# A change to a kernel

A Trainium2 kernel in Tile for eight cores. Each change is traced through the code before it is run; then its result is given, and at the end why.

## The inputs

From the reference program:

~~~python
D_MODEL = 1024
BATCH = 1
SEQ = 256
DEPTH = 1
DEC_BATCH = 1
DEC_SEQ = 256
PAST_LEN = 128
N_HEADS_GLA = 4
DV_GLA = D_MODEL // N_HEADS_GLA
DK_GLA = DV_GLA // 2
GLA_LOWRANK = 16
GLA_TAU = 16.0
N_HEADS_ML = 4
DV_ML = D_MODEL // N_HEADS_ML
DK_ML = DV_ML // 2
CONV_W = 3
D_FF = 2816
CHUNK = 64
EPS = 1e-6
GLA_QK = N_HEADS_GLA * DK_GLA
GLA_V = N_HEADS_GLA * DV_GLA
ML_QK = N_HEADS_ML * DK_ML
ML_V = N_HEADS_ML * DV_ML
IN_SIZES = (GLA_QK, GLA_QK, GLA_V, GLA_V, 2 * GLA_LOWRANK, 2 * ML_QK, ML_V, ML_V, 4 * N_HEADS_ML, D_MODEL, D_MODEL)
IN_OFFSETS = tuple(int(o) for o in np.cumsum(IN_SIZES)[:-1])
D_IN = int(sum(IN_SIZES))
kernel_name = "hybrid_gla_mlstm_macaron_encoder"
_drawn_inputs = setup_float32
def setup_float32(seed: int = 0) -> dict:
    key = jax.random.key(0)
    ks = jax.random.split(key, 24)
    f32 = jnp.float32
    def nrm(k, shape, scale):
        return jax.random.normal(k, shape, f32) * scale
    def gain(k, shape):
        return 1.0 + 0.02 * jax.random.normal(k, shape, f32)
    forget_bias = jnp.concatenate([jnp.zeros((N_HEADS_ML,), f32), jnp.linspace(3.0, 6.0, N_HEADS_ML, dtype=f32)])
    if_base = jnp.tile(forget_bias, 2)
    return {
        "x_prompt": jax.random.normal(ks[0], (BATCH, SEQ, D_MODEL), f32),
        "x_sample": jax.random.normal(ks[1], (DEC_BATCH, DEC_SEQ, D_MODEL), f32),
        "g_ffn1": gain(ks[2], (DEPTH, D_MODEL)),
        "w_ffn1_in": nrm(ks[3], (DEPTH, D_MODEL, 2 * D_FF), D_MODEL ** -0.5),
        "w_ffn1_out": nrm(ks[4], (DEPTH, D_FF, D_MODEL), D_FF ** -0.5),
        "g_mix": gain(ks[5], (DEPTH, D_MODEL)),
        "w_in": nrm(ks[6], (DEPTH, D_MODEL, D_IN), D_MODEL ** -0.5),
        "gla_w2_fwd": nrm(ks[7], (DEPTH, GLA_LOWRANK, GLA_QK), GLA_LOWRANK ** -0.5),
        "gla_b2_fwd": nrm(ks[8], (DEPTH, GLA_QK), 0.1),
        "gla_w2_bwd": nrm(ks[9], (DEPTH, GLA_LOWRANK, GLA_QK), GLA_LOWRANK ** -0.5),
        "gla_b2_bwd": nrm(ks[10], (DEPTH, GLA_QK), 0.1),
        "gla_norm": gain(ks[11], (DEPTH, GLA_V)),
        "ml_conv_w": nrm(ks[12], (DEPTH, CONV_W, 2 * ML_QK), CONV_W ** -0.5),
        "ml_conv_b": nrm(ks[13], (DEPTH, 2 * ML_QK), 0.02),
        "ml_b_if": if_base + nrm(ks[14], (DEPTH, 4 * N_HEADS_ML), 0.1),
        "ml_norm": gain(ks[15], (DEPTH, ML_V)),
        "w_out": nrm(ks[16], (DEPTH, D_MODEL, D_MODEL), D_MODEL ** -0.5),
        "g_ffn2": gain(ks[17], (DEPTH, D_MODEL)),
        "w_ffn2_in": nrm(ks[18], (DEPTH, D_MODEL, 2 * D_FF), D_MODEL ** -0.5),
        "w_ffn2_out": nrm(ks[19], (DEPTH, D_FF, D_MODEL), D_FF ** -0.5),
        "g_final": gain(ks[20], (D_MODEL,)),
    }
def setup_float32(seed=0):
    import zlib
    import numpy as np
    out = dict(_drawn_inputs(seed))
    spreads = {}
    factors = {'g_ffn1': 5.495,
     'g_mix': 3.398,
     'gla_b2_fwd': 6.998,
     'gla_w2_bwd': 2.803,
     'gla_b2_bwd': 6.272,
     'gla_norm': 81.543,
     'ml_conv_b': 64.0,
     'ml_norm': 200.0,
     'g_ffn2': 36.57,
     'g_final': 25.829}
    for name, (base, spread) in spreads.items():
        noise = np.random.default_rng([zlib.crc32(name.encode()), seed]).standard_normal(out[name].shape)
        drawn = base * np.exp(spread * noise) if base else spread * noise
        out[name] = jnp.asarray(drawn.astype(out[name].dtype))
    for name, factor in factors.items():
        out[name] = (out[name] * factor).astype(out[name].dtype)
    return out
def setup_inputs():
    return {k: jnp.asarray(v).astype(jnp.bfloat16) for k, v in setup_float32(0).items()}
~~~

## The kernel

This version passes the check below. Parts that the changes do not touch are left out, as marked.

~~~python
import math
import numpy as np
import concourse.bass as bass
from concourse import mybir
BF = mybir.dt.bfloat16
F32 = mybir.dt.float32
U8 = mybir.dt.uint8
A = mybir.AluOpType
AF = mybir.ActivationFunctionType
ET = mybir.EngineType
AX = mybir.AxisListType.X
RG = [list(range(8))]
EPS = 1e-6
DK = 128
NEG = -1.0e30
KAPPA = 0.25 * DK ** -0.5
def input_shard_spec():
    eight = ("core_a", "core_b", "hbm")
    return {
        "w_ffn1_out": (None, eight, None),
        "w_ffn2_out": (None, eight, None),
    }
def const_tables():
    t = np.zeros((128, 136), np.float32)
    t[:, 0:128] = np.eye(128)
    c = t[:, 128:]
    c[65, 0] = -1.0
    c[3, 1] = -1.0
    c[67, 1] = 1.0
    c[32, 2] = 1.0
    c[65, 2] = 1.0
    c[34, 3] = 1.0
    c[67, 3] = -1.0
    c[3, 3] = 1.0
    c[:, 4] = EPS * DK
    c[:, 5] = EPS
    c[:, 6] = -0.5
    g = np.zeros((37, 3, 128), np.float32)
    for t4 in range(4):
        for base in (0, 32, 64):
            g[32 + t4, 2, base + t4] = 1.0
    return t, g
def kernel(tc, ins, outs):
    nc = tc.nc
    with tc.sbuf_pool(name="sb", bufs=1) as sb, tc.sbuf_pool(name="wk", bufs=2) as wk, \
            tc.psum_pool(name="ps", bufs=8) as psp, \
            tc.manual_schedule(engines={ET.PE, ET.Activation, ET.DVE, ET.Pool, ET.SP}):
        Body(tc, nc, ins, outs, sb, wk, psp).run()
class Body:
    def __init__(self, tc, nc, ins, outs, sb, wk, psp):
        self.tc, self.nc, self.ins, self.outs, self.sb, self.wk, self.psp = tc, nc, ins, outs, sb, wk, psp
    def run(self):
        tc, nc, ins, outs = self.tc, self.nc, self.ins, self.outs
        sb, wk, psp = self.sb, self.wk, self.psp
        V, S, G, PE = nc.vector, nc.scalar, nc.gpsimd, nc.tensor
        def T(shape, dt, name, tag=None):
            tag = tag or {"u20": "u10", "u21": "u11", "rB20": "rB10", "rB21": "rB11", "la0": "x00", "la1": "x01", "pre": "hT10", "cv": "hT11", "part210": "part1", "part211": "pm0", "bc0": "sr", "qk10": "a1", "x2f": "x00"}.get(name, name)
            return sb.tile(shape, dt, name=name, tag=tag)
        def W(shape, dt, name, tag=None):
            tag = tag or {"yout0": "junk", "yout1": "tnh1"}.get(name, name)
            return wk.tile(shape, dt, name=name, tag=tag)
        def P(shape, dt=F32):
            return psp.tile(shape, dt, name="ps")
        tabf, tabg = const_tables()
        wz = T([128, 256], BF, "wz")
        V.memset(wz[:], 0.0)
        onr = T([128, 130], BF, "onr")
        V.memset(onr[:], 1.0)
        ones = onr
        cf = T([128, 136], F32, "cf")
        g1r = T([8, 128], BF, "g1r")
        nc.scalar.dma_start(out=g1r[:], in_=ins["g_ffn1"][0].rearrange("(k p) -> k p", p=128))
        ident = T([128, 128], BF, "ident")
        G.memset(ident[:], 0.0)
        G.affine_select(out=ident[:], in_=ident[:], pattern=[[-1, 128]], compare_op=A.not_equal, fill=1.0, base=0, channel_multiplier=1)
        dummy = T([128, 1], F32, "dummy")
        S.activation(dummy[:], wz[:, 0:1], AF.Silu)
        nc.scalar.dma_start(out=cf[:], in_=nc.inline_tensor(tabf, name="k27_tabf")[:])
        def warm(n):
            p = P([128, 256])
            for _ in range(n):
                PE.matmul(p[:], lhsT=wz[:, 0:128], rhs=wz[:], start=True, stop=True)
        vhead = nc.vector.partition_id() // 2
        xs_in = [ins["x_prompt"][0], ins["x_sample"][0]]
        chain = []
        def after(d, inst):
            tc.add_manual_dep(d.ins, inst.ins.name, mybir.DependencyInfo(mybir.DependencyClass.Sync, mybir.DependencyReason.DATA), reason="pace loads")
        def load(out, in_, paced=False, gate=None):
            d = nc.sync.dma_start(out=out, in_=in_)
            if gate is not None:
                after(d, gate)
            if paced and len(chain) >= 2:
                after(d, chain[-2])
            if paced:
                chain.append(d)
            return d
        xt = {}
        def load_x(ch, s):
            xt[ch, s] = T([128, 1024], BF, f"x{ch}{s}")
            load(xt[ch, s][:], xs_in[s][ch * 128:(ch + 1) * 128, :])
        def load_wi(n, paced):
            wi = T([128, 8, 2, 384], BF, f"wi{n}", "wi")
            G.memset(wi[:, :, :, 352:384], 0.0)
            wv = ins[f"w_ffn{n}_in"][0].rearrange("(k p) f -> p k f", p=128)
            for kk in range(0, 8, 4):
                for j in range(2):
                    load(wi[:, kk:kk + 4, j, 0:352], wv[:, kk:kk + 4, bass.ds(pid * 352 + j * 2816, 352)], paced)
            return wi
        def load_wo(n, paced):
            wo = T([128, 3, 1024], BF, f"wo{n}", "wo")
            wov = ins[f"w_ffn{n}_out"][0]
            load(wo[:, 0:2, :], wov[0:256, :].rearrange("(k p) f -> p k f", p=128), paced)
            load(wo[0:96, 2, :], wov[256:352, :], paced)
            return wo
        load_x(0, 0)
        load_x(0, 1)
        pid = nc.sync.partition_id()
        head = pid // 2
        wi1 = load_wi(1, False)
        load_x(1, 0)
        wo1 = load_wo(1, False)
        load_x(1, 1)
        xsl = T([128, 2, 2, 128], BF, "xsl")
        for s in range(2):
            load(xsl[:, :, s, :], xs_in[s].rearrange("(c p) d -> p c d", p=128)[:, :, bass.ds(pid * 128, 128)])
        wv = ins["w_in"][0].rearrange("(k p) f -> p k f", p=128)
        wqk = T([128, 8, 512], BF, "wqk")
        def load_wqk(j):
            off = (0, 512, 3104, 3616)[j]
            load(wqk[:, :, j * 128:(j + 1) * 128], wv[:, :, bass.ds(head * 128 + off, 128)], True)
        wtm = T([128, 8, 1536], BF, "wtm")
        def load_wtm(j, gate=None):
            off = (1024, 4128, 2048, 6192, 5152, 7216)[j]
            load(wtm[:, :, j * 256:(j + 1) * 256], wv[:, :, bass.ds(head * 256 + off, 256)], True, gate)
        load_wqk(0)
        wlr = T([128, 8, 48], BF, "wlr")
        load(wlr[:, :, 0:32], wv[:, :, 3072:3104])
        load(wlr[:, :, 32:48], wv[:, :, 6176:6192])
        gsl = T([128, 2], BF, "gsl")
        load_wqk(1)
        for j, v in enumerate((ins["g_mix"][:, :], ins["g_ffn2"][:, :])):
            load(gsl[:, j:j + 1], v[:, bass.ds(pid * 128, 128)].rearrange("o p -> p o"))
        load_wqk(2)
        gcf = T([37, 384], F32, "gcf")
        load(gcf[:], nc.inline_tensor(tabg.reshape(37, 384), name="k27_tabg")[:])
        w2s = T([37, 3, 128], BF, "w2s")
        V.memset(w2s[:], 0.0)
        load(w2s[0:16, 0, :], ins["gla_w2_fwd"][0][:, bass.ds(head * 128, 128)])
        load(w2s[16:32, 1, :], ins["gla_w2_bwd"][0][:, bass.ds(head * 128, 128)])
        load_wqk(3)
        load(w2s[36:37, 0, :], ins["gla_b2_fwd"][:, bass.ds(head * 128, 128)])
        load(w2s[36:37, 1, :], ins["gla_b2_bwd"][:, bass.ds(head * 128, 128)])
        bv = ins["ml_b_if"][:].rearrange("o (t h) -> o t h", t=4)[:, :, bass.ds(head, 1)].rearrange("o t h -> o (t h)")
        for base in (0, 32, 64):
            load(w2s[36:37, 2, base:base + 4], bv)
        load_wtm(0)
        cwb = T([128, 2, 4], BF, "cwb")
        for j in range(2):
            load(cwb[:, j, 0:3], ins["ml_conv_w"][0][:, bass.ds(head * 128 + j * 512, 128)].rearrange("w p -> p w"))
        load(cwb[:, :, 3], ins["ml_conv_b"][0].rearrange("(j q) -> q j", j=2)[bass.ds(head * 128, 128), :])
        load_wtm(1)
        gnB = T([128, 256], BF, "gnB")
        load(gnB[:], ins["gla_norm"][:, bass.ds(head * 256, 256)].to_broadcast([128, 256]))
        mnB = T([128, 256], BF, "mnB")
        load(mnB[:], ins["ml_norm"][:, bass.ds(head * 256, 256)].to_broadcast([128, 256]))
        identf = cf[:, 0:128]
        selF = cf[0:68, 128:130]
        mh = cf[:, 134:135]
        rs = {(n, ch): T([128, 8, 128 if n == 2 else 256], BF, f"rs{n}{ch}") for n in (1, 2, 3) for ch in range(2) if (n, ch) != (3, 1)}
        ag = {(n, ch): T([128, 8, 128 if n == 1 else 256], BF, f"ag{n}{ch}") for n in (1, 2, 3) for ch in range(2) if (n, ch) not in ((2, 0), (3, 1))}
        sg = {(n, ch): T([128, 8, 1 if n == 1 else 2], F32, f"sg{n}{ch}") for n in (1, 2, 3) for ch in range(2) if (n, ch) != (3, 1)}
        for s in range(2):
            rs[3, 1, s] = T([128, 8, 128], BF, f"rs31{s}")
            ag[2, 0, s] = T([128, 8, 128], BF, f"ag20{s}")
            ag[3, 1, s] = T([128, 8, 128], BF, f"ag31{s}")
            sg[3, 1, s] = T([128, 8, 1], F32, f"sg31{s}")
        bufs = [t[:] for t in (*rs.values(), *ag.values(), *sg.values())]
        with tc.collective(replica_groups=RG, shared_outs=bufs, sems=22) as cc:
            sem_iter = iter(cc.sems)
            def a2a(dst, src):
                sem = next(sem_iter)
                inc = cc.remote_dma_broadcast_einops(dst[:], src, remote_sem=sem, rearrange="R p S f -> S p R f")
                cc.wait_inc(sem, inc, acquire=[dst[:]])
            def gather(dst, src):
                sem = next(sem_iter)
                inc = cc.remote_dma_broadcast_einops(dst[:], src, remote_sem=sem, repeat="R p f -> S p R f")
                cc.wait_inc(sem, inc, acquire=[dst[:]])
            def rsqrt_mean(out, src, n, shape):
                tmp = W(shape, F32, f"rm{shape[1]}")
                V.tensor_scalar(out=tmp[:], in0=src, scalar1=1.0 / n, scalar2=EPS, op0=A.mult, op1=A.add)
                G.tensor_tensor(out=out, in0=tmp[:], in1=mh.to_broadcast(shape), op=A.pow)
            def row_scale(out, cols, n, eng=None):
                p = P([128, n * 128])
                for s in range(n):
                    PE.matmul(p[:, s * 128:(s + 1) * 128], lhsT=cols[:, s:s + 1].to_broadcast([128, 128]), rhs=identf, start=True, stop=True)
                if eng is V:
                    V.tensor_copy(out, p[:])
                else:
                    S.copy(out, p[:])
            def total_rstd(out, sgt, n):
                t = W([128, 2], F32, "sgs")
                V.tensor_reduce(out=t[:, 0:n], in_=sgt[:].rearrange("p r n -> p n r"), op=A.add, axis=AX)
                G.tensor_tensor(out=out, in0=t[:, 0:n], in1=mh.to_broadcast([128, n]), op=A.pow)
            MM = (128, 128, 96)
            def ffn_ps():
                return [P([128, 3, 128]), P([128, 3, 128])]
            def ffn_in(ps, hT, wi, khs=(0, 1), js=(0, 1)):
                for kh in khs:
                    for j in js:
                        for m in range(3):
                            for k in range(4 * kh, 4 * kh + 4):
                                PE.matmul(ps[j][:, m, :], lhsT=wi[:, k, j, m * 128:(m + 1) * 128], rhs=hT(k), start=(k == 0 and m == 0), stop=(k == 7 and m == 2))
            def ffn_act(ps, rB, u, s):
                sl = slice(s * 128, s * 128 + 128)
                a1 = W([128, 3, 128], F32, "a1")
                si = W([128, 3, 128], F32, "si")
                V.tensor_tensor(out=a1[:], in0=ps[0][:], in1=rB[:, sl].unsqueeze(1).to_broadcast([128, 3, 128]), op=A.mult)
                S.activation(si[:], a1[:], AF.Silu)
                return lambda: V.tensor_tensor(out=u[:, :, sl], in0=ps[1][:], in1=si[:], op=A.mult)
            def ffn_out_T(u, wo, part, rB, qs=(0, 1, 2, 3)):
                for q in qs:
                    p = P([128, 2, 256])
                    for j in range(2):
                        m = q * 2 + j
                        for k in range(3):
                            PE.matmul(p[:, j, :], lhsT=wo[0:MM[k], k, m * 128:(m + 1) * 128], rhs=u[0:MM[k], k, :], start=(k == 0), stop=(k == 2))
                    last = V.scalar_tensor_tensor(out=part[:, q * 2:q * 2 + 2, :], in0=p[:], scalar=0.5, in1=rB[:].unsqueeze(1).to_broadcast([128, 2, 256]), op0=A.mult, op1=A.mult)
                return last
            def ffn_out_tok(u, wo, s, r, dst):
                for hf in range(2):
                    p = P([128, 4, 128])
                    for k in range(3):
                        PE.matmul(p[:], lhsT=u[0:MM[k], k, s * 128:(s + 1) * 128], rhs=wo[0:MM[k], k, hf * 512:(hf + 1) * 512], start=(k == 0), stop=(k == 2))
                    if hf == 0:
                        S.mul(out=dst(hf), in_=p[:], mul=r)
                    else:
                        V.tensor_scalar(out=dst(hf), in0=p[:], scalar1=r, scalar2=None, op0=A.mult)
            warm(11)
            g1 = T([128, 8], F32, "g1")
            hT1, rc1, rB1 = {}, {}, {}
            ssx = {}
            def x_square(ch, s):
                if s == 0:
                    rc1[ch] = T([128, 2], F32, f"rc1{ch}")
                    ssx[ch] = W([128, 2], F32, "ss")
                junk = W([128, 1024], BF, "junk")
                S.activation(junk[:], xt[ch, s][:], AF.Square, accum_out=ssx[ch][:, s:s + 1])
            def x_transpose(ch, s):
                if s == 0:
                    h = T([128, 8, 2, 128], BF, f"hT1{ch}")
                    hT1[ch] = h
                ps = []
                for kh in range(2):
                    p = P([128, 4, 128], BF)
                    for k in range(4):
                        PE.transpose(p[:, k, :], xt[ch, s][:, (kh * 4 + k) * 128:(kh * 4 + k + 1) * 128], ident[:])
                    ps.append(p)
                return ps
            def x_evac_v(ch, s, kh, p):
                V.tensor_tensor(out=hT1[ch][:, kh * 4:kh * 4 + 4, s, :], in0=p[:], in1=g1[:, kh * 4:kh * 4 + 4].unsqueeze(2).to_broadcast([128, 4, 128]), op=A.mult)
            def x_evac_s(ch, s, kh, p):
                for k in range(4):
                    S.mul(out=hT1[ch][:, kh * 4 + k, s, :], in_=p[:, k, :], mul=g1[:, kh * 4 + k:kh * 4 + k + 1])
            def hv(ch, s):
                return lambda k: hT1[ch][:, k, s, :]
            def make_rB1(ch):
                rB1[ch] = T([128, 256], F32, f"rB1{ch}")
                row_scale(rB1[ch][:], rc1[ch], 2)
            pg = P([128, 8], BF)
            PE.transpose(pg[:], g1r[:], ident[0:8, 0:8])
            V.tensor_copy(g1[:], pg[:])
            x0 = x_transpose(0, 0)
            x_square(0, 0)
            x1 = x_transpose(0, 1)
            warm(4)
            x_evac_v(0, 0, 0, x0[0])
            x_evac_s(0, 0, 1, x0[1])
            x_evac_v(0, 1, 0, x1[0])
            x_evac_v(0, 1, 1, x1[1])
            x_square(0, 1)
            rsqrt_mean(rc1[0][:], ssx[0][:], 1024, [128, 2])
            upf = T([128, 128], F32, "upf")
            lof = T([128, 128], F32, "lof")
            mF = T([128, 256], F32, "mF")
# ... lines 285 to 304 left out
            make_rB1(0)
            uA = T([128, 3, 256], BF, "u10")
            rest = []
            for q in range(2):
                ffn_in(psA[q], hv(0, q), wi1, (1,), (0,))
                rest.append(ffn_act(psA[q], rB1[0], uA, q))
            for q in range(2):
                ffn_in(psA[q], hv(0, q), wi1, (1,), (1,))
                rest[q]()
            x0 = x_transpose(1, 0)
            x_square(1, 0)
            x_evac_v(1, 0, 0, x0[0])
            x_evac_s(1, 0, 1, x0[1])
            partA = T([128, 8, 256], BF, "part10", "part0")
            ffn_out_T(uA, wo1, partA, rB1[0], (0, 1, 2))
            x1 = x_transpose(1, 1)
            x_evac_v(1, 1, 0, x1[0])
            ffn_out_T(uA, wo1, partA, rB1[0], (3,))
            a2a(rs[1, 0], partA[:])
            x_square(1, 1)
            rsqrt_mean(rc1[1][:], ssx[1][:], 1024, [128, 2])
            x_evac_v(1, 1, 1, x1[1])
            w2x = T([72, 3, 128], F32, "w2x")
            G.memset(w2x[:], 0.0)
            G.tensor_add(w2x[0:37].rearrange("p a b -> p (a b)"), w2s[:].rearrange("p a b -> p (a b)"), gcf[:])
            maskF = T([128, 128], U8, "maskF")
            maskB = T([128, 128], U8, "maskB")
# ... lines 332 to 360 left out
            psB = [ffn_ps(), ffn_ps()]
            uB = T([128, 3, 256], BF, "u11")
            ffn_in(psB[0], hv(1, 0), wi1, (0, 1), (0,))
            make_rB1(1)
# ... lines 365 to 371 left out
            x1f = T([128, 2, 256], F32, "x1f")
            def sum_slots(slots, last=None, first=None):
                p = P([128, 256])
                slots = list(slots) + ([last] if last is not None else [])
# ... lines 376 to 380 left out
            def send_sumsq(n, ch, sq, gathered):
                pc_ = P([128, 2])
                for s in range(2):
                    PE.matmul(pc_[:, s:s + 1], lhsT=sq[:, s * 128:(s + 1) * 128], rhs=ones[:, 0:1], start=True, stop=True)
                if gathered:
                    ssb = T([128, 2], F32, f"ssb{n}{ch}")
                    done = V.tensor_scalar(out=ssb[:], in0=pc_[:], scalar1=1.0 / 1024, scalar2=EPS / 8, op0=A.mult, op1=A.add)
                    gather(sg[n, ch], ssb[:])
                else:
                    ssb = T([128, 4, 2], F32, f"ssb{n}{ch}")
                    done = V.tensor_scalar(out=ssb[:], in0=pc_[:].unsqueeze(1).to_broadcast([128, 4, 2]), scalar1=1.0 / 1024, scalar2=EPS / 8, op0=A.mult, op1=A.add)
                    a2a(sg[n, ch], ssb[:].rearrange("p a (b o) -> p (a b) o", o=1))
                return done
# ... lines 394 to 430 left out
            Q = T([128, 2, 256], BF, "Q")
            K = T([128, 2, 256], BF, "K")
# ... lines 433 to 435 left out
            rB2, rc2, rh2 = {}, {}, {}
            def stats_rB2(ch):
                rc2[ch] = T([128, 2], F32, f"rc2{ch}")
                total_rstd(rc2[ch][:], sg[2, ch], 2)
                rh2[ch] = T([128, 2], F32, f"rh2{ch}")
                V.tensor_scalar(out=rh2[ch][:], in0=rc2[ch][:], scalar1=0.5, scalar2=None, op0=A.mult)
# ... lines 442 to 444 left out
            def proj_lr(ch):
                plr[ch] = P([72, 128])
                for k in range(8):
                    PE.matmul(plr[ch][:], lhsT=wlr2[:, k, :], rhs=ag[1, ch][:, k, :], start=(k == 0), stop=(k == 7))
            def proj_qk(ch, js):
                for j in js:
                    if (ch, j // 2) not in pqk:
                        pqk[ch, j // 2] = P([128, 2, 128])
                    for k in range(8):
                        PE.matmul(pqk[ch, j // 2][:, j % 2, :], lhsT=wqk[:, k, j * 128:(j + 1) * 128], rhs=ag[1, ch][:, k, :], start=(k == 0), stop=(k == 7))
# ... lines 455 to 457 left out
            def row_rstd(ch):
                rB[ch] = T([128, 128], F32, f"rB{ch}")
                row_scale(rB[ch][:], rT[ch], 1, V)
                rh[ch] = T([128, 1], F32, f"rh{ch}")
                V.tensor_scalar(out=rh[ch][:], in0=rT[ch][:], scalar1=0.5, scalar2=None, op0=A.mult)
                V.tensor_mul(lrx[ch][0:36, :], plr[ch][0:36, :], rB[ch][0:36, :])
            def proj_tm(ch, j, k0=0, k1=8):
                xa = ag[1, ch]
                if k0 == 0:
                    pt[ch, j] = P([128, 512])
                for k in range(k0, k1):
                    PE.matmul(pt[ch, j][:], lhsT=xa[:, k, :], rhs=wtm[:, k, j * 512:(j + 1) * 512], start=(k == 0), stop=(k == 7))
            pz, la, bc = {}, {}, {}
            def decay_mm(ch):
                pg_ = P([128, 128])
                PE.matmul(pg_[:], lhsT=w2x[:, 2, :], rhs=lrx[ch][:], start=True, stop=True)
                pz[ch] = P([128, 2, 128])
                for d in range(2):
                    PE.matmul(pz[ch][:, d, :], lhsT=w2x[:, d, :], rhs=lrx[ch][:], start=True, stop=True)
                la[ch] = T([128, 3, 128], F32, f"la{ch}")
                S.activation(la[ch][:, 2, :], pg_[:], AF.Softplus, scale=-1.0)
                S.copy(la[ch][32:36, 2, :], pg_[32:36, :])
                S.activation(la[ch][:, 0:2, :], pz[ch][:], AF.Softplus, scale=-1.0)
            def pre_scale(ch):
                r2 = rB[ch][:].unsqueeze(1).to_broadcast([128, 2, 128])
                V.tensor_tensor(out=pre[:, :, 1 + ch * 128:129 + ch * 128], in0=pqk[ch, 1][:], in1=r2, op=A.mult)
            def qk_scale(ch):
                r2 = rB[ch][:].unsqueeze(1).to_broadcast([128, 2, 128])
                qk1[ch] = T([128, 2, 128], F32, f"qk1{ch}")
                V.tensor_tensor(out=qk1[ch][:], in0=pqk[ch, 0][:], in1=r2, op=A.mult)
# ... lines 488 to 504 left out
            def decay_exp(ch):
                S.activation(E2[:, ch], bc[ch][:], AF.Exp, scale=1.0 / 16)
                S.activation(E1[:, ch], bc[ch][:], AF.Exp, scale=-1.0 / 16)
            def e(c):
                return E1[:, c // 2, 0, (c % 2) * 64 + 63:(c % 2) * 64 + 64]
            def eb(c):
                return E1[:, c // 2, 1, (c % 2) * 64:(c % 2) * 64 + 1]
            def blk(t, d, c):
                return t[:, d, c * 64:(c + 1) * 64]
# ... lines 514 to 521 left out
            def gla_k(ch):
                sl = slice(ch * 128, ch * 128 + 128)
                c1 = 2 * ch + 1
                V.tensor_tensor(out=K[:, :, sl], in0=qk1[ch][:, 1:2, :].to_broadcast([128, 2, 128]), in1=E2[:, ch], op=A.mult)
                sc(km[:, c1, :], blk(K, 1, c1), eb(c1))
            def gla_q(ch):
                sl = slice(ch * 128, ch * 128 + 128)
                V.tensor_tensor(out=Q[:, :, sl], in0=qk1[ch][:, 0:1, :].to_broadcast([128, 2, 128]), in1=E1[:, ch], op=A.mult)
# ... lines 530 to 538 left out
            def gla_qx(ch):
                if ch == 0:
                    sc(qx[:, 1, 0, :], blk(Q, 1, 0), eb(1), G)
                    G.tensor_copy(qx[:, 1, 1, :], blk(Q, 1, 1))
                else:
                    G.tensor_copy(qx[:, 0, 0, :], blk(Q, 0, 2))
                    sc(qx[:, 0, 1, :], blk(Q, 0, 3), e(2), G)
            def gla_att_mm(i):
                c0, c1 = 2 * i, 2 * i + 1
                sl = slice(i * 128, i * 128 + 128)
                pf = P([128, 2, 128])
                PE.matmul(pf[:, 0, :], lhsT=K[:, 0, sl], rhs=Q[:, 0, sl], start=True, stop=True)
                PE.matmul(pf[0:64, 0, 64:128], lhsT=km[:, c0, :], rhs=blk(Q, 0, c1), start=True, stop=True)
                PE.matmul(pf[64:128, 0, 0:64], lhsT=km[:, c1, :], rhs=blk(Q, 1, c0), start=True, stop=True)
                PE.matmul(pf[:, 1, :], lhsT=K[:, 1, sl], rhs=Q[:, 1, sl], start=True, stop=True)
                st["pf", i] = pf
            def gla_att_evac(i):
                pf = st["pf", i]
                V.copy_predicated(attF[i][:], maskF[:], pf[:, 0, :])
                V.copy_predicated(attB[i][:], maskB[:], pf[:, 1, :])
            def gla_attX(i):
                p = P([128, 128])
                PE.matmul(p[:], lhsT=kx[:, i, :, :].rearrange("p c t -> p (c t)"), rhs=qx[:, i, :, :].rearrange("p c t -> p (c t)"), start=True, stop=True)
                attX[i] = T([128, 128], BF, f"attX{i}")
                S.copy(attX[i][:], p[:])
            tmp_ = {}
            def tm_evac(ch, j):
                if j == 0:
                    t = T([128, 512], BF, f"vv{ch}")
                    vg[ch], vm[ch] = t[:, 0:256], t[:, 256:512]
                    S.mul(out=t[:], in_=pt[ch, 0][:], mul=rT[ch][:])
                else:
                    t = tmp_[ch, j] = W([128, 512], F32, f"tnh{j}")
                    S.activation(t[:], pt[ch, j][:], AF.Tanh, scale=rh[ch][:])
            def gate_a(ch):
                m = tmp_[ch, 1][:, 256:512]
                G.tensor_scalar(out=m, in0=m, scalar1=1.0, scalar2=rT[ch][:], op0=A.add, op1=A.mult)
                G.tensor_mul(m, m, gn4[:])
            def gate_a1(ch):
                t = tmp_[ch, 1]
                a1 = st["ga1", ch] = W([128, 256], F32, "ga1")
                V.scalar_tensor_tensor(out=a1[:], in0=t[:, 0:256], scalar=1.0, in1=pt[ch, 1][:, 0:256], op0=A.add, op1=A.mult)
            def gate_a2(ch):
                t = tmp_[ch, 1]
                a1 = st["ga1", ch]
                Ga[ch] = T([128, 256], F32, f"Ga{ch}")
                (V if ch == 0 else G).tensor_mul(Ga[ch][:], a1[:], t[:, 256:512])
            def gate_b1(ch):
                t = tmp_[ch, 2]
                V.scalar_tensor_tensor(out=t[:, 0:256], in0=t[:, 0:256], scalar=1.0, in1=mn4[:], op0=A.add, op1=A.mult)
            def gate_b2(ch):
                t = tmp_[ch, 2]
                Gb[ch] = T([128, 256], F32, f"Gb{ch}")
                V.scalar_tensor_tensor(out=Gb[ch][:], in0=t[:, 256:512], scalar=1.0, in1=t[:, 0:256], op0=A.add, op1=A.mult)
# ... lines 593 to 611 left out
            def ml_max(i, d):
                lo, hi = rng(i, d)
                m = mF[:, 256 - (hi - lo):256] if d == 0 else mB[:, 0:hi - lo]
                cm = cms[i, d] = T([128, 256], F32, f"cm{i}{d}")
                V.tensor_tensor_reduce(out=cm[:, lo:hi], in0=st["pc"][:, d, lo:hi], in1=m, scale=1.0, scalar=NEG, op0=A.add, op1=A.max, accum_out=Mx[:, i, d:d + 1])
            def ml_stats(i):
                nM = st["nM", i] = T([128, 2], F32, f"nM{i}")
                V.tensor_scalar(out=nM[:], in0=Mx[:, i], scalar1=-1.0, scalar2=math.log(KAPPA), op0=A.mult, op1=A.add)
                mt = T([128, 2], F32, f"mt{i}")
                V.tensor_add(mt[:], st["pF"][:, i], Mx[:, i])
# ... lines 622 to 624 left out
                em = st["em", i] = T([128, 2], F32, f"em{i}")
                S.activation(em[:], mt[:], AF.Exp, scale=-1.0)
            def ml_S(i):
                p = st["pS", i] = P([128, 256])
                PE.matmul(p[:], lhsT=mqk[:, 0, i * 128:(i + 1) * 128], rhs=mqk[:, 1, :], start=True, stop=True)
            def ml_den(i):
                for d in range(2):
                    lo, hi = rng(i, d)
                    cm = cms[i, d]
                    V.scalar_tensor_tensor(out=cm[:, lo:hi], in0=cm[:, lo:hi], scalar=1.0, in1=st["pS", i][:, lo:hi], op0=A.mult, op1=A.mult, accum_out=den[:, i, d:d + 1])
            def ml_den_abs(i):
                dn = st["dn", i] = T([128, 2], F32, f"dn{i}")
                V.scalar_tensor_tensor(out=dn[:], in0=den[:, i], scalar=-1.0, in1=den[:, i], op0=A.mult, op1=A.max)
# ... lines 638 to 642 left out
            def ml_comb_v(i):
                rd = st["rd", i]
                comb = T([128, 256], BF, f"comb{i}")
                cf_, cb_ = cms[i, 0], cms[i, 1]
                d0 = slice(i * 128, (i + 1) * 128)
                od, ol = (1, slice(128, 256)) if i == 0 else (0, slice(0, 128))
                S.mul(out=comb[:, ol], in_=cms[i, od][:, ol], mul=rd[:, od:od + 1])
                V.tensor_scalar(out=cf_[:, d0], in0=cf_[:, d0], scalar1=rd[:, 0:1], scalar2=None, op0=A.mult)
                V.scalar_tensor_tensor(out=comb[:, d0], in0=cb_[:, d0], scalar=rd[:, 1:2], in1=cf_[:, d0], op0=A.mult, op1=A.add)
                st["comb", i] = comb
            def ml_comb_t(i):
                comb = st["comb", i]
                p = P([128, 2, 128], BF)
                for j in (1 - i, i):
                    PE.transpose(p[:, j, :], comb[:, j * 128:(j + 1) * 128], ident[:])
                t = st["attM", i] = T([128, 2, 128], BF, f"attM{i}")
                S.copy(t[:], p[:])
            def rms(i, p, j):
                if ("ss", i) not in st:
                    st["ss", i] = W([128, 2], F32, "oss")
                jk = W([128, 256], BF, "ojunk")
                S.activation(jk[:], p, AF.Square, scale=(DK ** -0.5 if j == 0 else 1.0), accum_out=st["ss", i][:, j:j + 1])
            def rms_fin(i):
                ro = st["ro", i] = W([128, 2], F32, "ro")
                rsqrt_mean(ro[:], st["ss", i][:], 256, [128, 2])
            def out_gla(i):
                po = st["po", i] = P([128, 256])
                PE.matmul(po[:], lhsT=attF[i][:], rhs=vg[i], start=True, stop=False)
                PE.matmul(po[:], lhsT=attB[i][:], rhs=vg[i], start=False, stop=False)
                PE.matmul(po[:], lhsT=attX[1 - i][:], rhs=vg[1 - i], start=False, stop=True)
                rms(i, po[:], 0)
            def out_ma(i):
                ma = st["ma", i] = W([128, 256], F32, "ma")
                V.scalar_tensor_tensor(out=ma[:], in0=st["po", i][:], scalar=st["ro", i][:, 0:1], in1=Ga[i][:], op0=A.mult, op1=A.mult)
            def out_ml(i):
                p2 = st["p2", i] = P([128, 256])
                for j in (1 - i, i):
                    PE.matmul(p2[:], lhsT=st["attM", i][:, j, :], rhs=vm[j], start=(j == 1 - i), stop=(j == i))
                rms(i, p2[:], 1)
            def out_mb(i):
                mb = st["mb", i] = W([128, 256], F32, "mb")
                V.tensor_mul(mb[:], st["p2", i][:], Gb[i][:])
            def out_merge(i):
                mg = W([128, 256], BF, "mg")
                V.scalar_tensor_tensor(out=mg[:], in0=st["mb", i][:], scalar=st["ro", i][:, 1:2], in1=st["ma", i][:], op0=A.mult, op1=A.add)
                p = P([128, 2, 128], BF)
                for j in range(2):
                    PE.transpose(p[:, j, :], mg[:, j * 128:(j + 1) * 128], ident[:])
                mT = st["mT", i] = W([128, 2, 128], BF, "mT")
                V.tensor_copy(mT[:], p[:])
# ... lines 693 to 706 left out
            def finish_mix(ch):
# ... lines 708 to 711 left out
                for b in range(2):
# ... lines 713 to 718 left out
                    V.tensor_scalar(out=xb[:, sl], in0=p[:], scalar1=gs[:, 1:2], scalar2=None, op0=A.mult)
                    S.activation(sq[:, sl], p[:], AF.Square)
                    if ch == 0:
                        gather(ag[2, 0, b], xb[:, sl])
                if ch == 1:
                    gather(ag[2, 1], xb[:])
                def keep():
                    for b in range(2):
                        V.tensor_copy(x2f[:, ch, b * 128:b * 128 + 128], ps[b][:])
                return sq, keep
            proj_lr(0)
            total_rT(0)
            keepA()
            gn4 = T([128, 256], F32, "gn4")
            G.tensor_scalar(out=gn4[:], in0=gnB[:], scalar1=KAPPA, scalar2=0.0, op0=A.mult, op1=A.add)
            mn4 = T([128, 256], F32, "mn4")
            G.tensor_scalar(out=mn4[:], in0=mnB[:], scalar1=0.25, scalar2=0.0, op0=A.mult, op1=A.add)
            proj_qk(0, (2, 3))
            row_rstd(0)
# ... lines 738 to 742 left out
            load_wtm(3, cc.last_trigger)
            proj_tm(0, 0, 0, 4)
            send_sumsq(1, 1, sqB, False)
            done = cc.last_trigger
# ... lines 747 to 751 left out
            gfB = T([128, 128], BF, "gfB")
            load(gfB[:], ins["g_final"][:].unsqueeze(0)[:, bass.ds(pid * 128, 128)].to_broadcast([128, 128]), gate=done)
            for j in (4, 5):
                load_wtm(j)
            wout = T([128, 2, 1024], BF, "wout")
            load(wout[:], ins["w_out"][0][bass.ds(head * 256, 256), :].rearrange("(k p) f -> p k f", p=128), True)
            wi2 = load_wi(2, True)
            wo2 = load_wo(2, True)
            total_rT(1)
            ml_max(0, 0)
            proj_lr(1)
            proj_qk(1, (2,))
            row_rstd(1)
            proj_qk(1, (3,))
            proj_tm(0, 0, 4, 6)
            pre_scale(1)
            decay_mm(1)
            S.activation(dummy[:], wz[:, 0:1], AF.Exp)
            gate_scan(1)
            decay_scan(1)
            conv(1)
            ml_rows(1)
            proj_qk(1, (0, 1))
            mqk_fin = mqk_silu()
            ml_max(0, 1)
            ml_stats(0)
            mqk_fin()
            qk_scale(1)
            decay_exp(0)
            proj_tm(0, 0, 6, 8)
            ml_S(0)
            tm_evac(0, 0)
            ml_den(0)
            ml_den_abs(0)
            gla_k(0)
            ml_den_max(0)
            gla_km(0)
            ml_den_rec(0)
            ml_comb_v(0)
            gla_q(0)
            gla_qx(0)
            decay_exp(1)
            proj_tm(1, 0, 0, 4)
            ml_S(1)
            proj_tm(1, 0, 4, 8)
            gla_k(1)
            gla_kx(1)
            tm_evac(1, 0)
            ml_max(1, 0)
            ml_max(1, 1)
            proj_tm(0, 1)
            ml_comb_t(0)
            tm_evac(0, 1)
            gate_a(0)
            ml_stats(1)
# ... lines 807 to 811 left out
            gate_a2(0)
            ml_den_max(1)
            ml_den_rec(1)
            gla_q(1)
            gla_km(1)
            proj_tm(0, 2, 0, 4)
            gla_attX(1)
            proj_tm(0, 2, 4, 8)
            tm_evac(0, 2)
            gate_b1(0)
            out_ml(0)
            out_gla(0)
            rms_fin(0)
            gate_b2(0)
            out_mb(0)
            out_ma(0)
            gla_kx(0)
            gla_qx(1)
            proj_tm(1, 1)
            gla_att_mm(1)
            gla_attX(0)
            tm_evac(1, 1)
            out_merge(0)
            ml_comb_v(1)
            gla_att_evac(1)
            gate_a(1)
            out_proj(0)
            gate_a1(1)
            gate_a2(1)
            proj_tm(1, 2, 0, 4)
            ml_comb_t(1)
            proj_tm(1, 2, 4, 8)
            tm_evac(1, 2)
            sq20, keep0 = finish_mix(0)
            out_ml(1)
            out_gla(1)
            send_sumsq(2, 0, sq20, True)
            gate_b1(1)
            rms_fin(1)
            gate_b2(1)
            S.activation(dummy[:], wz[:, 0:1], AF.Silu)
            warm(8)
            out_mb(1)
            out_ma(1)
            def finish_ffn2(key, ss):
                n = len(ss)
                ch = key[1]
                p = P([128, n, 128])
                for i, s in enumerate(ss):
                    PE.matmul(p[:, i, :], lhsT=x2f[:, ch, s * 128:(s + 1) * 128], rhs=identf, start=(i == 0), stop=False)
                for r in range(8):
                    PE.matmul(p[:].rearrange("p s t -> p (s t)"), lhsT=ident[:], rhs=rs[key][:, r, :], start=False, stop=(r == 7))
                tag = "".join(map(str, key))
                xb = T([128, n, 128], BF, f"xb{tag}")
                done = V.tensor_tensor(out=xb[:], in0=p[:], in1=gfB[:].unsqueeze(1).to_broadcast([128, n, 128]), op=A.mult)
                gather(ag[key], xb[:].rearrange("p s t -> p (s t)"))
                ssb = T([128, n], F32, f"ssb{tag}")
                for i in range(n):
                    jk = W([128, 128], BF, "fjunk")
                    S.activation(jk[:], p[:, i, :], AF.Square, accum_out=ssb[:, i:i + 1])
                gather(sg[key], ssb[:])
                return done
            def store_stats(key, ss):
                n = len(ss)
                rc = T([128, n], F32, "rc" + "".join(map(str, key)))
                t = W([128, 2], F32, "sgs")
                V.tensor_reduce(out=t[:, 0:n], in_=sg[key][:].rearrange("p r n -> p n r"), op=A.add, axis=AX)
                rsqrt_mean(rc[:], t[:, 0:n], 1024, [128, n])
                return rc
            def store_scale(key, ss, rc, eng):
                a = ag[key][:].rearrange("p r (s t) -> p r s t", s=2 if key == (3, 0) else 1)
                ys = []
                for s in ss:
                    i = s if key == (3, 0) else 0
                    y = W([128, 8, 128], BF, f"yout{s}")
                    if eng is V:
                        V.tensor_scalar(out=y[:], in0=a[:, :, i, :], scalar1=rc[:, i:i + 1], scalar2=None, op0=A.mult)
                    else:
                        S.mul(out=y[:], in_=a[:, :, i, :], mul=rc[:, i:i + 1])
                    ys.append(y)
                return ys
            def store_dma(key, ss, ys, gate=None):
                ch = key[1]
                for s, y in zip(ss, ys):
                    d = nc.sync.dma_start(out=outs[s][0, ch * 128:(ch + 1) * 128, :], in_=y[:].rearrange("p r t -> p (r t)"))
                    if gate is not None:
                        after(d, gate)
            def h2(ch, s):
                return (lambda k: ag[2, 0, s][:, k, :]) if ch == 0 else (lambda k: ag[2, 1][:, k, s * 128:s * 128 + 128])
            psA = [ffn_ps(), ffn_ps()]
            uA = T([128, 3, 256], BF, "u20")
            ffn_in(psA[0], h2(0, 0), wi2, (0, 1), (0,))
            out_merge(1)
            stats_rB2(0)
            keep0()
            ffn_in(psA[0], h2(0, 0), wi2, (0, 1), (1,))
            out_proj(1)
            make_rB2(0)
            rest0 = ffn_act(psA[0], rB2[0], uA, 0)
            ffn_in(psA[1], h2(0, 1), wi2, (0, 1), (0,))
            rest0()
            sq21, keep1 = finish_mix(1)
            rest1 = ffn_act(psA[1], rB2[0], uA, 1)
            ffn_in(psA[1], h2(0, 1), wi2, (0, 1), (1,))
            send_sumsq(2, 1, sq21, True)
            rest1()
            keep1()
            partA = T([128, 8, 256], BF, "part20", "part0")
            for s in range(2):
                ffn_out_tok(uA, wo2, s, rh2[0][:, s:s + 1], lambda hf: partA[:, hf * 4:hf * 4 + 4, s * 128:(s + 1) * 128])
            a2a(rs[3, 0], partA[:])
            stats_rB2(1)
            psB = [ffn_ps(), ffn_ps()]
            uB = T([128, 3, 256], BF, "u21")
            ffn_in(psB[0], h2(1, 0), wi2, (0, 1), (0,))
            make_rB2(1)
            ffn_in(psB[0], h2(1, 0), wi2, (0, 1), (1,))
            rest0 = ffn_act(psB[0], rB2[1], uB, 0)
            ffn_in(psB[1], h2(1, 1), wi2, (0, 1), (0,))
            rest0()
            finish_ffn2((3, 0), (0, 1))
            rest1 = ffn_act(psB[1], rB2[1], uB, 1)
            ffn_in(psB[1], h2(1, 1), wi2, (0, 1), (1,))
            rest1()
            for s in range(2):
                partB = T([128, 8, 128], BF, f"part21{s}")
                ffn_out_tok(uB, wo2, s, rh2[1][:, s:s + 1], lambda hf: partB[:, hf * 4:hf * 4 + 4, :])
                a2a(rs[3, 1, s], partB[:])
            st3 = store_stats((3, 0), (0, 1))
            finish_ffn2((3, 1, 0), (0,))
            ys = store_scale((3, 0), (0,), st3, S)
            gate = finish_ffn2((3, 1, 1), (1,))
            ys += store_scale((3, 0), (1,), st3, S)
            store_dma((3, 0), (0, 1), ys, gate)
            for s in range(2):
                key = (3, 1, s)
                store_dma(key, (s,), store_scale(key, (s,), store_stats(key, (s,)), V))
~~~

## The check

Each version is built for the chip and then run in the instruction-level simulator with its race detector on. The run must end, and the outputs must be finite and agree with the reference within bounds. A version can fail by a data race, a semaphore race, a deadlock, NaN or inf, wrong values, a read of memory that it has not written, or a refusal by the build. The simulator fills memory that was never written with NaN and refuses most reads of bytes that still belong to an earlier tile. Tile gives a tile its slot at its first write; tiles of one tag take their slots in the order in which the code first writes them, while other ready work may be reordered; a deadlock over slots is found when the kernel is built. The race detector takes semaphore waits and drains, with what follows from them, as order. Queue order serves between TensorE's matmuls and transposes, except in the row-tile case below; on another engine it does not order a compute instruction's write after an earlier compute instruction's read, whatever the distance. It also counts as data races, when nothing orders them, two engines on one PSUM bank and 32-partition quadrant, reads included; two matmuls from different row tiles of one tiling mode into one bank and quadrant; and two Pool instructions in which different Q7 cores both read or both write the same 16 partitions, the cores being counted from each operand's start partition. A wait on an engine's compute instruction covers its earlier compute instructions. Most reads of SBUF or PSUM bytes last written under another tensor's name are refused, padding included.

## Change 1, to the kernel above

~~~diff
--- before.py
+++ after.py
@@ -32,8 +32,7 @@
     c[34, 3] = 1.0
     c[67, 3] = -1.0
     c[3, 3] = 1.0
-    c[:, 4] = EPS * DK
-    c[:, 5] = EPS
+    c[:, 5] = 1.0
     c[:, 6] = -0.5
     g = np.zeros((37, 3, 128), np.float32)
     for t4 in range(4):
@@ -70,18 +69,20 @@
         cf = T([128, 136], F32, "cf")
         g1r = T([8, 128], BF, "g1r")
         nc.scalar.dma_start(out=g1r[:], in_=ins["g_ffn1"][0].rearrange("(k p) -> k p", p=128))
+        xs_in = [ins["x_prompt"][0], ins["x_sample"][0]]
+        xt = {(0, 1): T([128, 1024], BF, "x01")}
+        nc.scalar.dma_start(out=xt[0, 1][:], in_=xs_in[1][0:128, :])
         ident = T([128, 128], BF, "ident")
         G.memset(ident[:], 0.0)
         G.affine_select(out=ident[:], in_=ident[:], pattern=[[-1, 128]], compare_op=A.not_equal, fill=1.0, base=0, channel_multiplier=1)
         dummy = T([128, 1], F32, "dummy")
         S.activation(dummy[:], wz[:, 0:1], AF.Silu)
-        nc.scalar.dma_start(out=cf[:], in_=nc.inline_tensor(tabf, name="k27_tabf")[:])
+        nc.scalar.dma_start(out=cf[:], in_=nc.inline_tensor(tabf, name="k28_tabf")[:])
         def warm(n):
             p = P([128, 256])
             for _ in range(n):
                 PE.matmul(p[:], lhsT=wz[:, 0:128], rhs=wz[:], start=True, stop=True)
         vhead = nc.vector.partition_id() // 2
-        xs_in = [ins["x_prompt"][0], ins["x_sample"][0]]
         chain = []
         def after(d, inst):
             tc.add_manual_dep(d.ins, inst.ins.name, mybir.DependencyInfo(mybir.DependencyClass.Sync, mybir.DependencyReason.DATA), reason="pace loads")
@@ -94,7 +95,6 @@
             if paced:
                 chain.append(d)
             return d
-        xt = {}
         def load_x(ch, s):
             xt[ch, s] = T([128, 1024], BF, f"x{ch}{s}")
             load(xt[ch, s][:], xs_in[s][ch * 128:(ch + 1) * 128, :])
@@ -113,7 +113,6 @@
             load(wo[0:96, 2, :], wov[256:352, :], paced)
             return wo
         load_x(0, 0)
-        load_x(0, 1)
         pid = nc.sync.partition_id()
         head = pid // 2
         wi1 = load_wi(1, False)
@@ -142,7 +141,7 @@
             load(gsl[:, j:j + 1], v[:, bass.ds(pid * 128, 128)].rearrange("o p -> p o"))
         load_wqk(2)
         gcf = T([37, 384], F32, "gcf")
-        load(gcf[:], nc.inline_tensor(tabg.reshape(37, 384), name="k27_tabg")[:])
+        load(gcf[:], nc.inline_tensor(tabg.reshape(37, 384), name="k28_tabg")[:])
         w2s = T([37, 3, 128], BF, "w2s")
         V.memset(w2s[:], 0.0)
         load(w2s[0:16, 0, :], ins["gla_w2_fwd"][0][:, bass.ds(head * 128, 128)])
@@ -227,14 +226,14 @@
                     last = V.scalar_tensor_tensor(out=part[:, q * 2:q * 2 + 2, :], in0=p[:], scalar=0.5, in1=rB[:].unsqueeze(1).to_broadcast([128, 2, 256]), op0=A.mult, op1=A.mult)
                 return last
             def ffn_out_tok(u, wo, s, r, dst):
-                for hf in range(2):
-                    p = P([128, 4, 128])
+                for q in range(4):
+                    p = P([128, 2, 128])
                     for k in range(3):
-                        PE.matmul(p[:], lhsT=u[0:MM[k], k, s * 128:(s + 1) * 128], rhs=wo[0:MM[k], k, hf * 512:(hf + 1) * 512], start=(k == 0), stop=(k == 2))
-                    if hf == 0:
-                        S.mul(out=dst(hf), in_=p[:], mul=r)
+                        PE.matmul(p[:], lhsT=u[0:MM[k], k, s * 128:(s + 1) * 128], rhs=wo[0:MM[k], k, q * 256:(q + 1) * 256], start=(k == 0), stop=(k == 2))
+                    if q % 2 == 0:
+                        S.mul(out=dst(q), in_=p[:], mul=r)
                     else:
-                        V.tensor_scalar(out=dst(hf), in0=p[:], scalar1=r, scalar2=None, op0=A.mult)
+                        V.tensor_scalar(out=dst(q), in0=p[:], scalar1=r, scalar2=None, op0=A.mult)
             warm(11)
             g1 = T([128, 8], F32, "g1")
             hT1, rc1, rB1 = {}, {}, {}
@@ -272,7 +271,7 @@
             x0 = x_transpose(0, 0)
             x_square(0, 0)
             x1 = x_transpose(0, 1)
-            warm(4)
+            warm(1)
             x_evac_v(0, 0, 0, x0[0])
             x_evac_s(0, 0, 1, x0[1])
             x_evac_v(0, 1, 0, x1[0])
@@ -316,8 +315,8 @@
             x_evac_v(1, 0, 0, x0[0])
             x_evac_s(1, 0, 1, x0[1])
             partA = T([128, 8, 256], BF, "part10", "part0")
+            x1 = x_transpose(1, 1)
             ffn_out_T(uA, wo1, partA, rB1[0], (0, 1, 2))
-            x1 = x_transpose(1, 1)
             x_evac_v(1, 1, 0, x1[0])
             ffn_out_T(uA, wo1, partA, rB1[0], (3,))
             a2a(rs[1, 0], partA[:])
@@ -661,6 +660,9 @@
                 if ("ss", i) not in st:
                     st["ss", i] = W([128, 2], F32, "oss")
                 jk = W([128, 256], BF, "ojunk")
+                if (i, j) == (0, 1):
+                    V.tensor_tensor_reduce(out=jk[:], in0=p, in1=p, scale=1.0, scalar=0.0, op0=A.mult, op1=A.add, accum_out=st["ss", i][:, j:j + 1])
+                    return
                 S.activation(jk[:], p, AF.Square, scale=(DK ** -0.5 if j == 0 else 1.0), accum_out=st["ss", i][:, j:j + 1])
             def rms_fin(i):
                 ro = st["ro", i] = W([128, 2], F32, "ro")
@@ -761,9 +763,10 @@
             ml_max(0, 0)
             proj_lr(1)
             proj_qk(1, (2,))
+            proj_tm(0, 0, 4, 5)
             row_rstd(1)
             proj_qk(1, (3,))
-            proj_tm(0, 0, 4, 6)
+            proj_tm(0, 0, 5, 6)
             pre_scale(1)
             decay_mm(1)
             S.activation(dummy[:], wz[:, 0:1], AF.Exp)
@@ -779,8 +782,9 @@
             qk_scale(1)
             decay_exp(0)
             proj_tm(0, 0, 6, 8)
+            tm_evac(0, 0)
+            proj_tm(1, 0, 0, 2)
             ml_S(0)
-            tm_evac(0, 0)
             ml_den(0)
             ml_den_abs(0)
             gla_k(0)
@@ -791,7 +795,7 @@
             gla_q(0)
             gla_qx(0)
             decay_exp(1)
-            proj_tm(1, 0, 0, 4)
+            proj_tm(1, 0, 2, 4)
             ml_S(1)
             proj_tm(1, 0, 4, 8)
             gla_k(1)
@@ -818,9 +822,9 @@
             gla_attX(1)
             proj_tm(0, 2, 4, 8)
             tm_evac(0, 2)
-            gate_b1(0)
             out_ml(0)
             out_gla(0)
+            gate_b1(0)
             rms_fin(0)
             gate_b2(0)
             out_mb(0)
@@ -829,28 +833,30 @@
             gla_qx(1)
             proj_tm(1, 1)
             gla_att_mm(1)
+            tm_evac(1, 1)
+            proj_tm(1, 2, 0, 2)
+            out_merge(0)
             gla_attX(0)
-            tm_evac(1, 1)
-            out_merge(0)
             ml_comb_v(1)
             gla_att_evac(1)
             gate_a(1)
+            proj_tm(1, 2, 2, 4)
             out_proj(0)
             gate_a1(1)
             gate_a2(1)
-            proj_tm(1, 2, 0, 4)
             ml_comb_t(1)
             proj_tm(1, 2, 4, 8)
             tm_evac(1, 2)
             sq20, keep0 = finish_mix(0)
             out_ml(1)
             out_gla(1)
+            warm(4)
             send_sumsq(2, 0, sq20, True)
             gate_b1(1)
             rms_fin(1)
             gate_b2(1)
             S.activation(dummy[:], wz[:, 0:1], AF.Silu)
-            warm(8)
+            warm(3)
             out_mb(1)
             out_ma(1)
             def finish_ffn2(key, ss):
@@ -868,15 +874,17 @@
                 ssb = T([128, n], F32, f"ssb{tag}")
                 for i in range(n):
                     jk = W([128, 128], BF, "fjunk")
-                    S.activation(jk[:], p[:, i, :], AF.Square, accum_out=ssb[:, i:i + 1])
+                    S.activation(jk[:], p[:, i, :], AF.Square, scale=1.0 / 32, accum_out=ssb[:, i:i + 1])
                 gather(sg[key], ssb[:])
                 return done
             def store_stats(key, ss):
                 n = len(ss)
                 rc = T([128, n], F32, "rc" + "".join(map(str, key)))
                 t = W([128, 2], F32, "sgs")
-                V.tensor_reduce(out=t[:, 0:n], in_=sg[key][:].rearrange("p r n -> p n r"), op=A.add, axis=AX)
-                rsqrt_mean(rc[:], t[:, 0:n], 1024, [128, n])
+                jk = W([128, 8], F32, "sgj")
+                for i in range(n):
+                    V.tensor_tensor_reduce(out=jk[:], in0=sg[key][:, :, i], in1=cf[:, 133:134].to_broadcast([128, 8]), scale=1.0, scalar=EPS, op0=A.mult, op1=A.add, accum_out=t[:, i:i + 1])
+                G.tensor_tensor(out=rc[:], in0=t[:, 0:n], in1=mh.to_broadcast([128, n]), op=A.pow)
                 return rc
             def store_scale(key, ss, rc, eng):
                 a = ag[key][:].rearrange("p r (s t) -> p r s t", s=2 if key == (3, 0) else 1)
@@ -918,9 +926,10 @@
             keep1()
             partA = T([128, 8, 256], BF, "part20", "part0")
             for s in range(2):
-                ffn_out_tok(uA, wo2, s, rh2[0][:, s:s + 1], lambda hf: partA[:, hf * 4:hf * 4 + 4, s * 128:(s + 1) * 128])
+                ffn_out_tok(uA, wo2, s, rh2[0][:, s:s + 1], lambda q: partA[:, q * 2:q * 2 + 2, s * 128:(s + 1) * 128])
+                if s == 0:
+                    stats_rB2(1)
             a2a(rs[3, 0], partA[:])
-            stats_rB2(1)
             psB = [ffn_ps(), ffn_ps()]
             uB = T([128, 3, 256], BF, "u21")
             ffn_in(psB[0], h2(1, 0), wi2, (0, 1), (0,))
@@ -935,7 +944,7 @@
             rest1()
             for s in range(2):
                 partB = T([128, 8, 128], BF, f"part21{s}")
-                ffn_out_tok(uB, wo2, s, rh2[1][:, s:s + 1], lambda hf: partB[:, hf * 4:hf * 4 + 4, :])
+                ffn_out_tok(uB, wo2, s, rh2[1][:, s:s + 1], lambda q: partB[:, q * 2:q * 2 + 2, :])
                 a2a(rs[3, 1, s], partB[:])
             st3 = store_stats((3, 0), (0, 1))
             finish_ffn2((3, 1, 0), (0,))
@@ -945,4 +954,9 @@
             store_dma((3, 0), (0, 1), ys, gate)
             for s in range(2):
                 key = (3, 1, s)
-                store_dma(key, (s,), store_scale(key, (s,), store_stats(key, (s,)), V))
+                rc = store_stats(key, (s,))
+                y = W([128, 8, 128], BF, f"yout{s}")
+                for h in range(2):
+                    sl = slice(h * 4, h * 4 + 4)
+                    V.tensor_scalar(out=y[:, sl, :], in0=ag[key][:, sl, :], scalar1=rc[:, 0:1], scalar2=None, op0=A.mult)
+                    nc.sync.dma_start(out=outs[s][0, 128:256, h * 512:h * 512 + 512], in_=y[:, sl, :].rearrange("p r t -> p (r t)"))
~~~

### Trace

1. The hunks, in order.
   - `const_tables`: column 4 goes and column 5 becomes 1.0. Inline tables are renamed.
   - `x01` is loaded on the scalar queue, and `load_x(0, 1)` goes.
   - `ffn_out_tok`: four pieces `P([128, 2, 128])` replace two of `[128, 4, 128]`, with `dst(q)`.
   - `warm(4)` becomes `warm(1)`, and `x_transpose(1, 1)` moves ahead of three `ffn_out_T` pieces.
   - `rms`: for `(i, j) == (0, 1)` a Vector `tensor_tensor_reduce` replaces the Scalar Square.
   - `proj_tm(0, 0)`, `proj_tm(1, 0)` and `proj_tm(1, 2)` are split differently. `tm_evac(0, 0)`, `gate_b1(0)`, `tm_evac(1, 1)`, `out_merge(0)` and `gla_attX(0)` move. `warm(4)` is added and `warm(8)` becomes `warm(3)`.
   - `finish_ffn2` squares with scale 1/32, and `store_stats` sums with `cf[:, 133:134]` and a new tag `sgj`.
   - `stats_rB2(1)` moves into the `s` loop, and the last stores are split in halves.

2. Constants. Column 5 of `c` is column 128 + 5 = 133 of `cf`, which is 1.0 on all partitions. `selF` takes columns 128 and 129, and `mh` takes column 134, still -0.5. No printed line of the old code reads columns 132 or 133. Whether a left-out line does is not visible.

3. Is `x01` written before its first read, and under one name? `nc.scalar.dma_start(out=xt[0, 1][:], ...)` writes [128, 1024] from `xs_in[1][0:128, :]`, the same rows as `load_x(0, 1)`. The dictionary starts with that key, and `load_x` adds the others. `la1` shares the tag and is first written much later, in `decay_mm(1)`. The bytes are written before `x_transpose(0, 1)`, and Tile supplies the wait.

4. `ffn_out_tok`. At q = 0 the columns of `wo` are 0:256, at q = 2 they are 512:768, and at q = 3 they are 768:1024. Each product is [128, 256], which is 1 KiB in one bank. `dst(0)` is blocks 0:2 of `partA` and `dst(3)` is blocks 6:8, so all eight blocks are filled. Each q has its own PSUM tile, so the Scalar engine (q = 0, 2) and Vector (q = 1, 3) read different banks. The contraction runs 128 + 128 + 96 = 352 rows as before. The lambda is called within its own `s` trip.

5. `x_transpose(1, 1)` earlier. Two banks stay live across the three `ffn_out_T` tiles, which are freed one after another. The four `psA` banks were read by `rest[q]()` and the `x0` pair was evacuated just above. At most five are needed of eight.

6. Do the split projections still cover k once each? `proj_tm(0, 0)` runs 0–4, 4–5, 5–6, 6–8. `proj_tm(1, 0)` runs 0–2, 2–4, 4–8. `proj_tm(1, 2)` runs 0–2, 2–4, 4–8. Only the k = 0 call allocates and starts, and only k = 7 stops. Groups opened between them use other tiles, hence other banks, so no start flag clears their bits.

7. Slots after the moves. Around `proj_tm(1, 0, 0, 2)` the live tiles known from print are `st["pc"]`, `pt[1, 0]` and `pS`; `pt[0, 0]` has its evacuation issued just before. Around `proj_tm(1, 2, 0, 2)` they are `pt[1, 1]`, `pt[1, 2]`, `pf`, then the merge and attX tiles: five. `out_proj` is partly unseen, but `gla_att_evac(1)` frees `pf` before it. The added `warm(4)` has no reader, so its bank is freed by PE itself. No cycle appears in printed lines.

8. The changed `rms`. `out_ml(0)` makes `p2 = st["p2", i] = P([128, 256])` and calls `rms(i, p2[:], 1)` with i = 0. The condition `(i, j) == (0, 1)` holds, so this line runs on Vector: `V.tensor_tensor_reduce(out=jk[:], in0=p, in1=p, scale=1.0, ...)`. Here `p` is `p2[:]`, a PSUM operand, in both tensor places. Is that legal? The PSUM page of the Trainium skill allows a VectorE instruction at most one tensor input from PSUM. With two, the chip reads the second as zeros and raises no error. The exemptions are pointer scalars and two match-instruction pairs, and this is neither. Both inputs being the same tile does not make them one input.

9. What would follow if it ran by that rule? The product is p times 0, so the accumulated sum of squares is 0 instead of the row's energy. `rms_fin(0)` would then give (0 + 1e-6)^-0.5 = 1000 for column 1. `out_merge(0)` multiplies `st["mb", 0]` by that, so the mLSTM half of chunk 0 has a wrong scale, which is finite and carried into `out_proj(0)`. The old line, a Scalar Square of a single PSUM input, was legal. The printed Vector instructions that read PSUM pair it with SBUF: `ps[1]` with `si`, `pS` with `cm`, `p2` with `Gb`.

10. Remaining parts of that instruction: `accum_out` is an fp32 column of `oss`, and `jk` is a bf16 SBUF tile of [128, 256]. Column 0 is written by the Scalar Square in `out_gla(0)`. `gate_b1(0)` touches only `tnh2` and `mn4`, which `out_ml(0)` and `out_gla(0)` do not touch, so its later place changes no value.

11. `store_stats`. Squares scaled by 1/32 give a sum divided by 1024; eight ranks times 1.0 with initial EPS give mean + EPS, matching the old `rsqrt_mean`. `in0=sg[key][:, :, i]` is [128, 8] and the broadcast is [128, 8], both SBUF fp32. For key (3, 0), i takes 0 and 1; for (3, 1, s), only 0. `t` is written before Pool reads it.

12. `stats_rB2(1)` between s = 0 and s = 1 waits for `sg[2, 1]`, whose gather was sent by `send_sumsq(2, 1, sq21, True)` earlier on every core. It needs nothing from `a2a(rs[3, 0], ...)`, so no cross-core cycle arises.

13. Last stores. h = 0 covers ranks 0:4 and columns 0:512; h = 1 covers ranks 4:8 and columns 512:1024. `yout0` and `yout1` each remain 2048 bytes per partition, fitting their tags, and both halves are written before their DMAs.

14. Weighing. One fault stands, and it is certain on every schedule: the double PSUM input in `rms`. It breaks an operand rule visible at the instruction's construction, so the forecast is a refusal by the build. Should the build let it through and the zeros be modelled, wrong values would follow; should neither be checked, the rest of the change reads as sound.

Verdict before the run: the build refuses it (chance of passing: 19 in 100).

### Result

The version was refused by the build.

~~~text
AssertionError: custom_op TENSOR_TENSOR_REDUCE: in0 and in1 are both PSUM; copy one to SBUF first
~~~

## Trying a fix

Step 8 found this fault. The message's TENSOR_TENSOR_REDUCE is the Vector line in `rms`; its `in0` and `in1` are both `p`, a view of PSUM tile `p2`. A repair can give one input from SBUF and keep the sum on Vector. No other printed Vector line repeats the slip.

~~~diff
--- before.py
+++ after.py
@@ -662,5 +662,7 @@
                 jk = W([128, 256], BF, "ojunk")
                 if (i, j) == (0, 1):
-                    V.tensor_tensor_reduce(out=jk[:], in0=p, in1=p, scale=1.0, scalar=0.0, op0=A.mult, op1=A.add, accum_out=st["ss", i][:, j:j + 1])
+                    pc = W([128, 256], F32, "mb")
+                    V.tensor_copy(pc[:], p)
+                    V.tensor_tensor_reduce(out=jk[:], in0=p, in1=pc[:], scale=1.0, scalar=0.0, op0=A.mult, op1=A.add, accum_out=st["ss", i][:, j:j + 1])
                     return
                 S.activation(jk[:], p, AF.Square, scale=(DK ** -0.5 if j == 0 else 1.0), accum_out=st["ss", i][:, j:j + 1])
~~~

The reduce now has one PSUM input and an fp32 SBUF copy of the same values, so the sum of squares is right. The copy shares tag `mb`, whose two slots then serve the copy, `mb` of chunk 0 and `mb` of chunk 1; the third first write waits only for the reduce, long issued. No space is added. The remaining risk is a fault the refusal hid: PSUM slots around left-out lines, or the bf16 `out` of the reduce. Chance of passing: 82 in 100.

The patched version passed the check.

The pass confirms that the assertion is gone and that the patched version builds, runs and agrees with the reference in the simulator; it was not run on a chip. The patch cures the fault: the reduce has one PSUM input and an fp32 SBUF copy. Every hunk of the change stays, the sum on Vector included. It costs one more Vector instruction and a slot of tag `mb`, so `mb` of chunk 1 now waits for the reduce. A tile of its own tag would avoid that wait at the price of space.

## Why change 1 failed

The deciding rule is in the message, and the PSUM page of the Trainium skill states it too: a VectorE instruction may take at most one tensor input from PSUM. One tile given twice still fills both inputs. Before the change, `S.activation(jk[:], p, AF.Square, ...)` took this row sum with a single PSUM tensor input, so the rule could not be broken there.

On a chip. The build refuses this version, so no program exists and nothing reaches a chip.

The trace in hindsight. The trace forecast a refusal by the build, and by the real cause: step 8 decided it by following `p2[:]` into both `in0` and `in1`.
Step 7 is wrong about what the print shows. `out_proj` is not "partly unseen": no line of its body is printed. `st["pc"]` is not "known from print" to be a PSUM tile, since its allocation is left out; `st["pF"]`, which `ml_stats(1)` still reads later, stands the same way and is not listed.
Step 5 is false in "The four `psA` banks were read by `rest[q]()`": each `rest[q]()` reads only `ps[1]`, and `ps[0]` was read by the first instruction of `ffn_act`. All four were read all the same, so its count stands.
The patched version keeps every other hunk and passed, so the open doubts on slots (step 7) and on columns 132 and 133 (step 2) are settled for the check, and the finding on `stats_rB2(1)` (step 12) is borne out. Steps 2 and 7 rested partly on left-out lines.

To carry over. When a sum of squares moves from a one-input Scalar Square to a two-input Vector reduce, check which memory each tensor input lies in: a PSUM tile passed as both `in0` and `in1` breaks the limit of one PSUM tensor input, which holds for every Vector instruction outside the two match-instruction pairs.
